# A change to a kernel

A Trainium2 kernel in raw Bass. Each change is traced through the code before it is run; then its result is given, and at the end why.

## The inputs

From the reference program:

~~~python
D_MODEL = 2048
BATCH = 1
SEQ = 256
DEPTH = 2
N_MIXERS = 4
WIDTH = D_MODEL
EPS = 1e-6
CONV_WIDTH = 31
HG_HEAD_DIM = 128
HG_HEADS = WIDTH // HG_HEAD_DIM
HG_CHUNK = 64
DA_HEAD_DIM = 128
DA_HEADS = WIDTH // (2 * DA_HEAD_DIM)
DA_V_DIM = 2 * DA_HEAD_DIM
ROPE_THETA = 500000.0
ROPE_DIM = DA_HEAD_DIM // 4
Q_BLOCK = 128
FN_GROUPS = 8
FN_GROUP_DIM = WIDTH // FN_GROUPS
N_CONV = len(range(0, DEPTH, N_MIXERS))
N_HGRN = len(range(1, DEPTH, N_MIXERS))
N_DIFF = len(range(2, DEPTH, N_MIXERS))
N_FNET = len(range(3, DEPTH, N_MIXERS))
DEPTH_2 = 1
NUM_MIXERS = 2
ATT_HEAD_DIM = 64
ATT_Q_HEADS = D_MODEL // ATT_HEAD_DIM
ATT_KV_HEADS = ATT_Q_HEADS // 8
ATT_GROUP = ATT_Q_HEADS // ATT_KV_HEADS
WINDOW = 128
ATT_BLOCK = WINDOW
ROPE_THETA_2 = 10000.0
QKV_WIDTH = (ATT_Q_HEADS + 2 * ATT_KV_HEADS) * ATT_HEAD_DIM
SSM_D_INNER = 2 * D_MODEL
SSM_HEAD_DIM = 64
SSM_HEADS = SSM_D_INNER // SSM_HEAD_DIM
SSM_GROUPS = 8
SSM_HEADS_PER_GROUP = SSM_HEADS // SSM_GROUPS
def setup_inputs(seed=0):
    out = dict(first_inputs(seed))
    for name, value in second_inputs(seed + 1).items():
        if name != "x":
            out[name + "_2"] = value
    return out
def setup_inputs(seed=0):
    import zlib
    import numpy as np
    out = dict(_drawn_inputs(seed))
    spreads = {}
    factors = {'conv_norm': 3.629,
     'conv_dw_b': 2.884,
     'conv_ln_g': 4.503,
     'conv_ln_b': 5.29,
     'hgrn_o_norm': 5.939,
     'mixer_norm_2': 8.0,
     'ffn_norm_2': 6.002,
     'attn_q_norm_2': 8.0,
     'attn_k_norm_2': 8.0,
     'attn_sinks_2': 41.104}
    for name, (base, spread) in spreads.items():
        noise = np.random.default_rng([zlib.crc32(name.encode()), seed]).standard_normal(out[name].shape)
        drawn = base * np.exp(spread * noise) if base else spread * noise
        out[name] = jnp.asarray(drawn.astype(out[name].dtype))
    for name, factor in factors.items():
        out[name] = (out[name] * factor).astype(out[name].dtype)
    return out
~~~

## The kernel

This version passes the check below. Parts that the changes do not touch are left out, as marked.

~~~python
from contextlib import ExitStack
import numpy as np
import concourse.bass as bass
from concourse import mybir
F32 = mybir.dt.float32
F32R = mybir.dt.float32r
I32 = mybir.dt.int32
ACT = mybir.ActivationFunctionType
ALU = mybir.AluOpType
AX = mybir.AxisListType
P = 128
D = 2048
S = 256
# ... lines 14 to 35 left out
QUARTER = P // 4
# ... lines 37 to 40 left out
ACT_TAKES = 4
# ... lines 42 to 65 left out
        self.last = {k: i for i, (k, c) in enumerate(self.seq) if c == chunks - 1}
# ... lines 67 to 100 left out
    def put(self, tick, step):
        self.setdefault(tick, []).append(step)
        return self
# ... lines 104 to 109 left out
def build(nc, t, out):
    ph = phases()
    ctx = ExitStack()
    with ctx:
        def sb(stack, name, shape, dt=F32):
            return stack.enter_context(nc.sbuf_tensor(name, shape, dt))
        def sem(name):
            return ctx.enter_context(nc.semaphore(name))
# ... lines 118 to 133 left out
        primed = sb(ctx, "align_turned", [P, 24])[:, 0:1]
        mix = ExitStack()
        more_s = ExitStack()
        E_more = sb(more_s, "E_more", [P, 2, 2, HPG, S])
        more_s.close()
        y_hi = sb(mix, "y_hi", [P, KT, S], F32R)
        ones = sb(mix, "ones", [P, P])
        lmask = sb(mix, "lmask", [P, len(LEVELS) + 2 - ACT_TAKES, QUARTER], I32)
        sb(mix, "align_masks", [P, (len(LEVELS) + 2 - ACT_TAKES) * QUARTER])
        wmask = sb(mix, "wmask", [P, 3 * P])
        inv_freq = sb(mix, "inv_freq", [P, HD // 2])
        onorm = sb(mix, "onorm", [P, P])
        qkn = sb(mix, "qkn", [P, 2, HD])
        sinks = sb(mix, "sinks", [P, QH])
        posi = sb(mix, "posi", [P, TB], I32)
        lbt = sb(mix, "lbt", [P, 2, 2, KT])
        lbj = sb(mix, "lbj", [P, 2, 2, HPG])
        cs = sb(mix, "cs", [P, 2, TB, HD // 2])
        sb(mix, "align_low", [P, 40])
        conv_s = ExitStack()
        y_lo = sb(conv_s, "y_lo", [P, KT, S], F32R)
        vpad = sb(conv_s, "vpad", [P, KT, VP])
        cy = sb(conv_s, "cy", [P, KT, S])
        szt = sb(conv_s, "szt", [P, KT, S])
        atok = sb(conv_s, "atok", [P, TB, GC])
        sg = sb(conv_s, "sg", [P, TB, GC])
        xT = szt
        sq = sb(conv_s, "sq", [P, TB, GC])
        ln_std = sb(conv_s, "ln_std", [P, S])
        ln_rstd = sb(conv_s, "ln_rstd", [P, S])
        conv_s.close()
        hs = ExitStack()
        o_all = sb(hs, "o_all", [P, 4, TB, GC])
        qtok = sb(hs, "qtok", [P, TB, GC])
        aftok = sb(hs, "aftok", [P, TB, GC])
        abtok = sb(hs, "abtok", [P, TB, GC])
        vtok = sb(hs, "vtok", [P, TB, GC])
        sz = sb(hs, "sz", [P, TB, GC])
        qT = sb(hs, "qT", [P, HPG, S])
        kf = sb(hs, "kf", [P, HPG, S])
        kb = sb(hs, "kb", [P, HPG, S])
        Bc = sb(hs, "Bc", [P, HPG, S])
        Xc = sb(hs, "Xc", [P, HPG, S])
        E = sb(hs, "E", [P, 2, 2, HPG, S])
        ST = sb(hs, "ST", [P, 2, HPG, 2, P])
        SB = sb(hs, "SB", [P, HPG, 2, QUARTER])
        sb(hs, "align_blocks", [P, HPG, 2, QUARTER])
        back = sb(hs, "back", [P, 2, HPG])
        ssh = sb(hs, "ssh", [P, 3, 2 * HPG])
        powers = sb(hs, "powers", [P, 2 * HPG])
        gate_rows = (aftok, abtok, qtok, sz)
        lf_back = qtok[:, :, :].rearrange("p a (b c) -> p (a b) c", c=S)
        hs.close()
        yl2 = ExitStack()
        hy_lo = sb(yl2, "hy_lo", [P, KT, S], F32R)
        apad = sb(yl2, "apad", [P, 5, TB, GC])
        PT = sb(yl2, "PT", [P, 8, 3 * P])
        kvtok = PT[:, :, :].rearrange("p a b -> p (a b)")[:, 0:TB * GC].rearrange("p (a b) -> p a b", a=TB)
        aq = sb(yl2, "aq", [P, TB, GC])
        vrows = apad[:, 3:5, :, :].rearrange("p a b (c d) -> p (a b c) d", d=KVH * HD)
        asq = apad[:, 0, :, :]
        ar = apad[:, 1, :, :]
        kdup = apad[:, 3, :, :].rearrange("p a (b c d) -> p a b c d", b=KVH, c=2)
        kT = sb(yl2, "kT", [P, KVH, S])
        aqT = sb(yl2, "aqT", [P, 4, S])
        sm = sb(yl2, "sm", [P, 9, 4 * P])
        rot = sb(yl2, "rot", [P, 2, 4, TB, HD // 2])
        ang = sb(yl2, "ang", [P, 3, TB, HD // 2])
        posf = sb(yl2, "posf", [P, TB])
        ast = sb(yl2, "ast", [P, 9, 16])
        yl2.close()
        mix.close()
        f_hi = sb(ctx, "f_hi", [P, FKT, S], F32R)
        f_lo = sb(ctx, "f_lo", [P, FKT, S], F32R)
        fq = sb(ctx, "fq", [P, TB, GC])
        fT = sb(ctx, "fT", [P, HPG, S])
        acc = ctx.enter_context(nc.psum_tensor("acc", [P, 2, TB, GC], F32))
        T = ctx.enter_context(nc.psum_tensor("T", [P, 4, 512], F32))
        T01 = T[:, 0:2, :]
        T23 = T[:, 2:4, :]
# ... lines 214 to 219 stand in the diff
        hi_ready, split_ready, chunk_used = sem("hi_ready"), sem("split_ready"), sem("chunk_used")
        pair_free = [sem("pair_free0"), sem("pair_free1")]
        small_in, table_in, x_in = sem("small_in"), sem("table_in"), [sem(f"x_in{k}") for k in range(4)]
        const_ready, feat_in, xT_in = sem("const_ready"), sem("feat_in"), [sem(f"xT_in{k}") for k in range(len(TURNED_PARTS))]
        half_hi = sem("half_hi")
        first_hi, first_lo = sem("first_hi"), sem("first_lo")
        norm0_in = sem("norm0_in")
        powers_in = sem("powers_in")
        lb_diff, lb_ready = sem("lb_diff"), sem("lb_ready")
        x_done = sem("x_done")
        n_sq, n_ms, n_std, n_rstd, n_q, n_M, n_T, n_hi, n_lo = (
            sem(f"norm_{s}") for s in ("sq", "ms", "std", "rstd", "quarters", "moved", "T", "hi", "lo"))
        c_a, c_sg, c_v, c_T, c_pad, c_tap = (sem(f"conv_{s}") for s in ("a", "sg", "v", "T", "pad", "tap"))
        c_zq = sem("ln_zquarters")
        c_msum, c_mcopy, c_vcopy, c_vfold = (sem(f"ln_{s}") for s in ("msum", "mcopy", "vcopy", "vfold"))
        c_z, c_zT, c_zc, c_mean, c_d, c_sq, c_var, c_std, c_n, c_act, c_g, c_hi, c_lo = (
            sem(f"ln_{s}") for s in ("z", "zT", "zc", "mean", "d", "sq", "var", "std", "n", "act", "g", "hi", "lo"))
        g_raw, g_q, g_M, g_act, g_lb, g_D, g_E, g_G, g_mm, g_S = (
            sem(f"hgrn_{s}") for s in ("raw", "quarters", "moved", "act", "lb", "D", "E", "G", "mm", "S"))
        g_sb, g_K = sem("hgrn_blocks"), sem("hgrn_keys")
        g_av, g_o, g_ss, g_std, g_on, g_zr, g_z, g_y, g_yT, g_hi, g_lo = (
            sem(f"hgrn_{s}") for s in ("av", "o", "ss", "std", "on", "zr", "z", "y", "yT", "yhi", "ylo"))
        a_cs, a_ang, a_ev, a_sq, a_ss, a_std, a_rp, a_T, a_cp = (
            sem(f"att_{s}") for s in ("cs", "ang", "ev", "sq", "ss", "std", "rope", "T", "cp"))
        a_s, a_sm, a_m, a_p, a_inv, a_n, a_pt, a_o, a_hi, a_lo = (
            sem(f"att_{s}") for s in ("s", "sm", "m", "p", "inv", "n", "pt", "o", "yhi", "ylo"))
        a_rows = sem("att_rows")
        def probabilities(h):
            return sm[:, h, P:2 * P], sm[:, h, 2 * P:4 * P]
        def mixed(i):
            return T[:, :, 2 * i * QUARTER:2 * (i + 1) * QUARTER]
        def by_quarters(t, kt):
            return t[:, kt, :].rearrange("p (b a i) -> p a b i", b=TB, a=4)
        def with_sink(h):
            s = sm[:, :, :].rearrange("p a b -> p (a b)")
            return s[:, 4 * P * h + P - 1:4 * P * h + 2 * P], s[:, 4 * P * h + 2 * P:4 * P * h + 4 * P + 1]
        f_g, f_q, f_M, f_h, f_l = (sem(f"ffn_{s}") for s in ("g", "quarters", "moved", "hi", "lo"))
        out_ready, out_done, half_done = sem("out_ready"), sem("out_done"), sem("half_done")
        def by_channel(t):
            return t.rearrange("p a (b c) -> p (a b) c", c=S)
        spare = vpad[:, :, :].rearrange("p a b -> p (a b)")[:, 0:2 * TB * GC].rearrange("p (z a b) -> p z a b", z=2, a=TB)
        x_quarters = (None, (atok[:, :, :], spare[:, 0, :, :]), 2 * (sm[:, 0:2, :],), (aq[:, :, :], kvtok))
        x_moved = (None, (by_channel(sq[:, :, :]), by_channel(spare[:, 1, :, :])), 2 * (by_channel(sm[:, 2:4, :]),), (by_channel(ar), by_channel(asq)))
        z_rows = (sg, sg, szt[:, 12:16, :].rearrange("p a b -> p (a b)").rearrange("p (a b) -> p a b", a=TB), atok)
        z_quarters = (None, spare[:, 0, :, :], sg, fg)
        def on_tensor(s):
            return 3 if s == 2 else 4
        def moved_buffers(s):
            return 1 if s == 2 else 2
        def groups_turned(s):
            return sum(on_tensor(i) for i in range(1, s))
        def x_turned(s, k, q):
            if k >= on_tensor(s):
                return T[:, q // 2, (q % 2) * S:(q % 2 + 1) * S]
            return x_moved[s][k % 2][:, q, :]
        def own_block(t, a, b):
            return t[a * QUARTER:(a + 1) * QUARTER, :, :].rearrange("p t (k b i) -> p t k b i", k=HPG, b=4)[:, :, :, b, :]
        def turned_block(t, a, b):
            return t[b * QUARTER:(b + 1) * QUARTER, :, :].rearrange("p k (t a i) -> p t k a i", t=TB, a=4)[:, :, :, a, :]
        def rounded(ap):
            return ap.bitcast(F32)
        def flat(ap):
            return ap.rearrange("p a b -> p (a b)")
        def norm_of(s, kt):
            return feat[:, kt, R_NORM0 + s:R_NORM0 + s + 1] if s else norm0[:, kt:kt + 1]
        def group_columns(k):
            return slice(k * GC, (k + 1) * GC)
        def slots(base, i):
            return base + i, i % SLOTS, base * (16 // SLOTS) + 16 * (i // SLOTS + 1)
        block = ctx.enter_context(nc.Block())
        @block.sync
        def _(sp):
            def turned_in(k):
                kt = slice(*TURNED_PARTS[k])
                sp.dma_start(xT[:, kt, :], t["x_turned"][k]).then_inc(xT_in[k], 16)
            def x_rows_in(k):
                sp.dma_start(x[:, :, group_columns(k)], t["x"].rearrange("a (b p) d -> p (a b) d", p=P)[:, :, group_columns(k)]
                             ).then_inc(x_in[k], 16)
            def features_in():
                sp.dma_start(feat[:, :, :], t["features"]).then_inc(feat_in, 16)
# ... lines 300 to 362 left out
        def _(pool):
            nc.gpsimd.memset(eps[:, 0:1], EPS).then_inc(const_ready, 1)
            nc.gpsimd.memset(eps[:, 1:2], LN_MIN).then_inc(const_ready, 1)
            nc.gpsimd.memset(ones[:, :], (QUARTER * D) ** -0.5).then_inc(const_ready, 1)
# ... lines 367 to 422 left out
            def v_rows():
                pool.wait_ge(a_ev, 1)
                pool.wait_ge(a_T, 1)
                for a in range(4):
                    for b in range(4):
                        nc.gpsimd.tensor_copy(vrows[a * QUARTER:(a + 1) * QUARTER, b::4, :], kvtok[b * QUARTER:(b + 1) * QUARTER, :, KVH * HD:])
# ... lines 429 to 467 left out
        def _(pe):
# ... lines 469 to 474 left out
            def warm():
                pe.wait_ge(const_ready, 3)
                for i in range(WARM):
                    nc.tensor.matmul(T[:, 0, 0:P], ones[:, :], ones[:, :], start=True, stop=True)
# ... lines 479 to 515 left out
                        nc.tensor.matmul(o, hi[:, kt, a], w_hi[:, slot, kk, :], start=c == 0 and kk == 0, stop=False)
                        nc.tensor.matmul(o, hi[:, kt, a], w_lo[:, slot, kk, :], start=False, stop=False)
                        last = nc.tensor.matmul(o, lo[:, kt, a], w_hi[:, slot, kk, :], start=False,
                                                stop=c == p.chunks - 1 and kk == CK - 1)
                        if ends and (kk, tb) == (1, 0):
                            last.then_inc(half_done, 1)
                        if (kk, tb) == (0, 1):
                            for f in (hooks or {}).get(i - 0.5, ()):
                                f()
                    last.then_inc(chunk_used, 1)
                    for f in (hooks or {}).get(i, ()):
                        f()
            def x_turn(name, s, free):
                def step(k):
                    pe.wait_ge(x_done, 4 * (s - 1) + k + 1)
                    pe.wait_ge(*free)
                    transposes(T01, x[:, :, group_columns(k)], n_T)
                at = Hooks()
                for k in range(on_tensor(s), 4):
                    at.put(ph[name].end(k) + 2, lambda k=k: step(k))
                return at
            def normed(s):
                if s == 0:
                    return lambda c: pe.wait_ge(first_lo, c + 1)
                return lambda c: pe.wait_ge(n_lo, 4 * (s - 1) + c // 2 + 1)
            warm()
            def v_turn(j):
                if is_first(j):
                    pe.wait_ge(small_in, 16)
                pe.wait_ge(c_v, j + 1)
                if not is_first(j):
                    pe.wait_ge(c_pad, 2 * j)
                transposes(T01, atok, c_T)
            def ab(j):
                if is_first(j):
                    stream("conv_ab", j, h_hi, h_lo, None, normed(0))
                else:
                    stream("conv_ab", j, h_hi, h_lo, Hooks().put((0.5, 1, 4)[j - 1], lambda: v_turn(j - 1)))
            for j in range(4):
                ab(j)
            def z_turn(k):
                pe.wait_ge(c_z, k + 1)
                if k == 0:
                    pe.wait_ge(c_pad, 8)
                else:
                    pe.wait_ge(c_zc, 2 * k)
                transposes(T01, sg, c_zT)
            def quarter(i):
                return slice(i * QUARTER, (i + 1) * QUARTER)
            def mean(q0, q1):
                pe.wait_ge(c_tap, q1 * GROUP_TAPS)
                for kt in range(4 * q0, 4 * q1):
                    last = nc.tensor.matmul(T[quarter(kt % 4), 3, 0:S], ones[:, 0:QUARTER], cy[:, kt, :], start=kt < 4, stop=kt >= KT - 4)
                last.then_inc(c_msum, 1)
            def fold_mean():
                pe.wait_ge(c_mcopy, 1)
                nc.tensor.matmul(T[:, 3, 0:S], ones[:, :], ln_std[:, :], start=True, stop=True).then_inc(c_mean, 1)
            def variance(q):
                pe.wait_ge(c_sq, q + 1)
                for i in range(4):
                    last = nc.tensor.matmul(T[quarter(i), 2, 0:S], ones[:, 0:QUARTER],
                                            (atok, fg, sq)[q % 3].rearrange("p a (b c) -> p (a b) c", c=S)[:, i, :],
                                            start=q == 0, stop=q == 3)
                last.then_inc(c_var, 1)
            def fold_variance():
                pe.wait_ge(c_vcopy, 1)
                nc.tensor.matmul(T[:, 2, 0:S], ones[:, :], ln_rstd[:, :], start=True, stop=True).then_inc(c_vfold, 1)
            at = Hooks().put(4, lambda: v_turn(3))
            for k in range(FIRST_MOVED):
                at.put(8 * k + 12, lambda k=k: z_turn(k))
            at.put(14, lambda: mean(0, 3)).put(23, lambda: mean(3, 4)).put(23.5, fold_mean)
            for q in range(4):
                at.put((25, 26, 26, 26)[q], lambda q=q: variance(q))
            at.put(27, fold_variance)
            stream("conv_z", 0, h_hi, h_lo, at)
            stream("conv_out", 0, y_hi, y_lo, None,
                   lambda c: pe.wait_ge(c_lo, c + 1))
            def level(j, s):
                pe.wait_ge(g_G, 9 * j + s + 1)
                if s == 0:
# ... lines 596 to 602 stand in the diff
                        if s == 1:
                            last = nc.tensor.matmul(T[:, h // 2, (h % 2) * S + b * P:(h % 2) * S + b * P + P],
                                                    e[:, 0, h, b * P:(b + 1) * P], e[:, 1, h, (1 - b) * P:(2 - b) * P],
                                                    start=True, stop=True)
                            continue
                        n = HB if s == 2 else QUARTER
                        for i in range(P // n):
# ... lines 610 to 616 stand in the diff
                for h in range(HPG):
                    v = lambda s: vtok[:, s, h * P:(h + 1) * P]
                    for tb in range(TB):
                        o = T[:, tb, h * P:(h + 1) * P]
                        if across:
                            last = nc.tensor.matmul(o, ST[:, 0, h, 1 - tb, :], v(1 - tb), start=h == 0, stop=False)
                        else:
                            last = nc.tensor.matmul(o, ST[:, 1, h, tb, :], v(tb), start=False, stop=h == HPG - 1)
                return last
            def av_across(j):
                pe.wait_ge(g_raw, 4 * j + 4)
                pe.wait_ge(g_S, 9 * j + 2)
                av_products(True)
            def av(j):
                pe.wait_ge(g_sb, j + 1)
                av_products(False).then_inc(g_av, 1)
# ... lines 633 to 639 stand in the diff
                    stream("hgrn", j, h_hi, h_lo, x_turn("conv_out", 1, (c_zc, 8)).later(32), normed(1))
                else:
                    stream("hgrn", j, h_hi, h_lo, process(j - 1))
            for j in range(4):
                qaai(j)
            def gated_turn(k):
                pe.wait_ge(g_y, k + 1)
                if k < 2:
                    pe.wait_ge(*((g_o, 8) if k else (g_S, 36)))
                else:
                    pe.wait_ge(g_lo, 2 * (k - 1))
                transposes(gate_banks(k), gate_rows[k], g_yT)
            at = process(3)
            for k in range(4):
                at.put(GATE_AT[k], lambda k=k: gated_turn(k))
            stream("hgrn_z", 0, h_hi, h_lo, at)
            stream("hgrn_out", 0, y_hi, hy_lo, at.later(32),
                   lambda c: pe.wait_ge(g_lo, 2 * (c // 2 + 1)))
            def k_turn():
                pe.wait_ge(a_rp, 1)
                for h in range(KVH):
                    for tb in range(TB):
                        last = nc.tensor.transpose(T[:, h // 2, (h % 2) * S + tb * P:(h % 2) * S + tb * P + P],
                                                   kdup[:, tb, h, :, :].rearrange("p a b -> p (a b)"), ident[:, :])
                last.then_inc(a_T, 1)
            def q_turn(g):
                pe.wait_ge(a_rp, g + 2)
                pe.wait_ge(a_cp, 2)
                if g:
                    pe.wait_ge(a_sm, 8 * g)
                if g > 1:
                    pe.wait_ge(a_lo, 4 * (g - 1))
                transposes(T01, ar, a_T)
            def scores(g, half):
                pe.wait_ge(a_cp, 2 * (g + 2))
                if half:
                    pe.wait_ge(a_sm, 8 * g + 4)
                for h in range(4 * half, 4 * half + 4, 2):
                    heads = [(a, slice(HD * (a % 2), HD * (a % 2) + HD)) for a in (h, h + 1)]
                    for tb in range(TB):
                        for i in range(4):
                            n, at = i * QUARTER, tb * P + i * QUARTER
                            keys = slice(n, n + 5 * QUARTER) if tb else slice(0, n + QUARTER)
                            for a, r in heads:
                                last = nc.tensor.matmul(T[n:n + QUARTER, a % 4, tb * P + keys.start:tb * P + keys.stop],
                                                        aqT[r, a // 2, at:at + QUARTER], kT[r, g, keys], start=True, stop=True)
                                if at + QUARTER == S:
                                    last.then_inc(a_s, 1)
            def mix_v(g):
                pe.wait_ge(a_rows, 1)
                pe.wait_ge(a_pt, 4 * g + 4)
                pe.wait_ge(a_sm, 8 * (min(g + 1, 3) + 1))
                if g:
                    pe.wait_ge(a_lo, 4 * g)
                for tb in range(TB):
                    for step in range(5):
                        for a in range(4):
                            blocks = range(4 + a, 4 + a + 5) if tb else range(a + 1)
                            if step >= len(blocks):
                                continue
                            b, r = blocks[step], slice(a * QUARTER, (a + 1) * QUARTER)
                            key = b if b < 4 else b - 4
                            for c in range(2):
                                o = T[c * HD:(c + 1) * HD, a, :].rearrange("p (i t q) -> p i t q", t=TB, q=QUARTER)[:, 0:4, tb, :]
                                w = PT[r, c:8:2, b * QUARTER:(b + 1) * QUARTER]
                                last = nc.tensor.matmul(o, vrows[r, key, g * HD:(g + 1) * HD], w, start=step == 0, stop=step == len(blocks) - 1)
                last.then_inc(a_o, 1)
            at = Hooks().put(14, k_turn)
            for g in range(4):
                e = 16 + 8 * g
                at.put(e + 4, lambda g=g: q_turn(g))
                at.put(e + 5, lambda g=g: scores(g, 0)).put(e + (7 if g == 1 else 6.5), lambda g=g: scores(g, 1))
                at.put(e + 16, lambda g=g: mix_v(g))
            stream("kv_q", 0, h_hi, h_lo, x_turn("hgrn_out", 2, (g_lo, 8)).later(32).with_(at), normed(2))
            last_x = x_turn("att_out", 3, (a_lo, 16))
            stream("att_out", 0, y_hi, hy_lo, at.later(40).with_(last_x), lambda c: pe.wait_ge(a_lo, 2 * (c + 1)))
            def gu(j):
                if is_first(j):
                    stream("gate_up", j, h_hi, h_lo, last_x.later(32), normed(3))
                else:
# ... lines 720 to 725 left out
        def _(act):
# ... lines 727 to 791 left out
            def pad_copy(j):
                act.wait_ge(c_T, j + 1)
                for b in range(2):
                    A(vpad[:, bass.ds(4 * j + 2 * b, 2), PAD:PAD + S], T[:, b, :].rearrange("p (a b) -> p a b", a=2),
# ... lines 796 to 827 left out
            def z_copy(k):
                act.wait_ge(c_zT, k + 1)
                for b in range(2):
                    A(szt[:, 4 * k + 2 * b:4 * k + 2 * b + 2, :].rearrange("p a b -> p (a b)"), T[:, b, :],
# ... lines 832 to 839 left out
            def mean_copy():
                act.wait_ge(c_msum, 2)
                A(ln_std[:, :], T[:, 3, 0:S], ACT.Copy).then_inc(c_mcopy, 1)
            def variance_copy():
                act.wait_ge(c_var, 4)
                A(ln_rstd[:, :], T[:, 2, 0:S], ACT.Copy).then_inc(c_vcopy, 1)
            def ln_root():
                act.wait_ge(c_vfold, 1)
                A(ln_std[:, :], T[:, 2, 0:S], ACT.Sqrt, bias=eps[:, 0:1]).then_inc(c_std, 1)
# ... lines 849 to 916 left out
            def take(j, s):
                act.wait_ge(g_mm, 9 * j + s + 1)
                if s == 0:
                    A(SB[:, :, :, :].rearrange("p a b c -> p (a b c)"), T[:, 2, 0:S], ACT.Copy).then_inc(g_S, 1)
                    return
                if s == 1:
                    if not is_first(j):
                        act.wait_ge(g_av, j)
                    A(ST[:, 0, :, :, :].rearrange("p a b c -> p (a b c)"), flat(T01), ACT.Copy).then_inc(g_S, 1)
                    return
                c = LEVELS[s - 2]
                ps = T[:, 2 + s % 2, 0:2 * HPG * c].rearrange("p (a c) -> p a c", c=c)
                for i in range(P // c):
                    r, o = slice(i * c, (i + 1) * c), (i ^ 1) * c
                    last = A(ST[r, 1, :, :, o:o + c].rearrange("p a b c -> p (a b) c"), ps[r, :, :], ACT.Copy)
                last.then_inc(g_S, 1)
            def blocks(j):
                act.wait_ge(g_S, 9 * j + 9)
                for i in range(4):
                    r = slice(i * QUARTER, (i + 1) * QUARTER)
# ... lines 937 to 943 left out
            def process(j):
# ... lines 945 to 947 left out
                at.put(11, lambda: take(j, 0)).put(12, lambda: cross_keys(j)).put(13, lambda: cross_queries(j))
                for s in range(1, 9):
                    if s > 1:
                        at.put(14 if s == 2 else 11 + 2 * s, lambda s=s: exp(j, s))
                    if s < ACT_TAKES:
                        at.put((15, 17, 20)[s - 1], lambda s=s: take(j, s))
# ... lines 954 to 998 left out
            def qk_copy(g):
                act.wait_ge(a_T, g + 2)
                dst = kT if g < 0 else aqT
                for b in range(2):
                    A(flat(dst[:, 2 * b:2 * b + 2, :]), T[:, b, :], ACT.Copy).then_inc(a_cp, 1)
# ... lines 1004 to 1048 left out
        def _(dve):
# ... lines 1050 to 1127 left out
            def taps(j):
                for i in range(GROUP_TAPS):
# ... lines 1130 to 1132 left out
                    y = T[:, 2, q * S:(q + 1) * S]
# ... lines 1134 to 1162 left out
            def centre():
                settle()
                dve.wait_ge(c_mean, 1)
                for q in range(4):
                    block = cy[:, 4 * q:4 * q + 4, :]
                    TT(block, block, T[:, 3, 0:S].unsqueeze(1).to_broadcast([P, 4, S]), ALU.subtract).then_inc(c_d, 1)
# ... lines 1169 to 1199 left out
            ln_scale(1)
            weight_low(left + 3)
            at = Hooks()
            for u in range(8):
                at.put((0, 1, 2, 3, 6, 7, 10, 11)[u], lambda u=u: ln_gate(u))
                if u > 1:
                    at.put((0, 1, 3, 4, 6, 7)[u - 2], lambda u=u: ln_scale(u))
                at.put((1, 2, 3, 4, 7, 8, 11, 12)[u], lambda u=u: ln_lo(u))
            at.put(5, lambda: z_turned(3))
            stream("conv_out", 0, at.with_(x_norm("conv_out", 1)))
            dve.wait_ge(lb_ready, 2)
            V.tensor_scalar(lbt[:, :, 0, :], lbt[:, :, 0, :], LN_MIN, None, ALU.max)
            settle()
            dve.wait_ge(table_in, 16 * 8)
            def bounds_of(j):
                if not is_first(j):
                    dve.wait_ge(g_act, 6 * j)
                V.tensor_copy(lbj[:, :, :, :], lbt[:, :, :, bass.ds(4 * j, 4)]).then_inc(g_lb, 1)
            def diagonal_f(j):
                dve.wait_ge(g_lb, j + 1)
                dve.wait_ge(g_act, 6 * j + 1)
                for h in range(HPG):
                    V.tensor_scalar(E[:, 1, 1, h, :], kf[:, h, :], lbj[:, 0, 1, h:h + 1], None, ALU.mult)
                settle()
            def diagonal_b(j):
                dve.wait_ge(g_act, 6 * j + 3)
                for h in range(HPG):
                    last = STT(out=E[:, 1, 1, h, :], in0=kb[:, h, :], scalar=lbj[:, 1, 1, h:h + 1],
                               in1=E[:, 1, 1, h, :], op0=ALU.mult, op1=ALU.add)
                last.then_inc(g_G, 1)
            def scan_f(j):
                dve.wait_ge(g_act, 6 * j + 2)
                for h in range(HPG):
                    V.tensor_tensor_scan(Bc[:, h, :], Bc[:, h, :], Bc[:, h, :], 0.0, ALU.add, ALU.bypass)
            def scan_b(j):
                dve.wait_ge(g_act, 6 * j + 4)
                lf = lf_back
                for h in range(HPG):
                    V.tensor_tensor_scan(Xc[:, h, 1:S], lf[:, h, 0:S - 1], lf[:, h, 0:S - 1], 0.0, ALU.add, ALU.bypass)
                V.memset(Xc[:, :, 0:1], 0.0)
                settle()
            def keys(j, d):
                dve.wait_ge(g_act, 6 * j + 5 + d)
                if d == 0:
                    TT(kf[:, :, :], kf[:, :, :], Bc[:, :, :], ALU.subtract)
                else:
                    TT(kb[:, :, :], kb[:, :, :], Xc[:, :, :], ALU.add)
                    V.tensor_scalar(back[:, 0, :], Bc[:, :, P - 1], -1.0, None, ALU.mult)
                    V.tensor_scalar(back[:, 1, :], Xc[:, :, P], -1.0, None, ALU.mult)
                    settle().then_inc(g_D, 1)
            def halves(a, c):
                v = a.rearrange("p h (b two c) -> p (h b) two c", two=2, c=c)
                return v[:, :, 0, :], v[:, :, 1, :]
            def bounds(c):
                n = HPG * S // (2 * c)
                f = halves(Bc[:, :, :], c)[0][:, :, c - 1:c]
                b = halves(Xc[:, :, :], c)[1][:, :, 0:1]
                return f.to_broadcast([P, n, c]), b.to_broadcast([P, n, c])
            def width(s):
                return LEVELS[s - 2]
            def diffs(j, s):
                e = operands(s)
                dve.wait_ge(g_mm, 9 * j + max(1, s - 3))
                c = width(s)
                rf, rb = bounds(c)
                fr, bl = halves(Bc[:, :, :], c)[1], halves(Xc[:, :, :], c)[0]
                kl, kr = halves(kf[:, :, :], c)[0], halves(kb[:, :, :], c)[1]
                gl, gr = halves(e[:, 0, :, :], c)
                ql, qr = halves(e[:, 1, :, :], c)
                TT(ql, rb, bl, ALU.subtract)
                TT(qr, fr, rf, ALU.subtract).then_inc(g_D, 1)
                TT(gl, rf, kl, ALU.add)
                TT(gr, kr, rb, ALU.subtract).then_inc(g_D, 1)
            def weigh(j, s):
                e = operands(s)
                dve.wait_ge(g_E, 8 * j + s)
                if s == 1:
                    dve.wait_ge(g_M, 3 * j + 3)
                TT(e[:, 1, :, :], e[:, 1, :, :], qT[:, :, :], ALU.mult).then_inc(g_G, 1)
            def take(j, s):
                settle()
                if s == ACT_TAKES:
                    dve.wait_ge(g_S, 9 * j + s)
                dve.wait_ge(g_mm, 9 * j + s + 1)
# ... lines 1284 to 1290 stand in the diff
                settle()
                V.tensor_scalar(ssh[:, 1, :], ssh[:, 0, :], 1.0 / P, EPS, ALU.mult, ALU.add).then_inc(g_ss, 1)
            def o_scale(j):
                dve.wait_ge(g_std, j + 1)
                e = E[:, 1, 0, :, :].rearrange("p a (b c) -> p (a b) c", c=P)
                TT(e, e, ssh[:, 2, :].unsqueeze(2).to_broadcast([P, 8, P]), ALU.mult)
                settle()
                TT(o_all[:, bass.ds(j, 1), :, :].rearrange("p z a (b c) -> p (z a b) c", c=P), e,
                   onorm[:, :].unsqueeze(1).to_broadcast([P, 8, P]), ALU.mult).then_inc(g_on, 1)
            def process(j, scale_later=0):
# ... lines 1301 to 1313 stand in the diff
            def quarters(j, i):
                dst, src = ((sz, aftok), (aftok, abtok), (abtok, qtok))[i]
                dve.wait_ge(g_raw, 4 * j + i + 1)
                if i == 0 and not is_first(j):
                    dve.wait_ge(g_M, 3 * j - 2)
                for tb in range(TB):
                    V.transpose(dst[:, tb, :], src[:, tb, :])
                settle().then_inc(g_q, 1)
            def qaai(j):
                at = x_norm("conv_out", 1).later(32) if is_first(j) else process(j - 1).with_(rest(j - 2))
                for i in range(3):
                    at.put((28, 30, 31)[i], lambda i=i: quarters(j, i))
                stream("hgrn", j, at)
            qaai(0)
            qaai(1)
            with dve.Fori(2, 4) as j:
                qaai(j)
            def gate(k):
                dve.wait_ge(g_on, k + 1)
                dve.wait_ge(*((g_zr, 4) if k == 3 else (g_z, k + 1)))
                TT(gate_rows[k][:, :, :], gate_rows[k][:, :, :], o_all[:, k, :, :], ALU.mult).then_inc(g_y, 1)
            def z_lo(k):
                for b in range(2):
                    dve.wait_ge(g_hi, 2 * k + b + 1)
                    kk = slice(4 * k + 2 * b, 4 * k + 2 * b + 2)
                    low(flat(hy_lo[:, kk, :]), gate_banks(k)[:, b, :], flat(y_hi[:, kk, :]), g_lo)
            at = Hooks().put(32, lambda: z_lo(0)).with_(process(3, 1)).with_(rest(2))
            for k in range(4):
                at.put((29, 30, 31, 35)[k], lambda k=k: gate(k))
                if k:
                    at.put(GATE_AT[k] + 4, lambda k=k: z_lo(k))
            stream("hgrn_z", 0, at)
            def angles():
                V.tensor_copy(posf[:, :], posi[:, :])
                settle()
                for tb in range(TB):
                    V.tensor_scalar(ang[:, 2, tb, :], inv_freq[:, :], posf[:, tb:tb + 1], None, ALU.mult)
                settle()
                a2 = ang[:, 2, :, :].rearrange("p a b -> p (a b)")
                c1 = 6.28125
                c2 = float(np.float32(TWO_PI - c1).view(np.uint32).__and__(np.uint32(0xFFFFF000)).view(np.float32))
                c3 = TWO_PI - c1 - c2
                magic = 1.5 * 2.0 ** 23
                for i, shift in enumerate((np.pi / 2, 0.0)):
                    a = ang[:, i, :, :].rearrange("p a b -> p (a b)")
                    turns = cs[:, i, :, :].rearrange("p a b -> p (a b)")
                    V.tensor_scalar(turns, a2, 1 / TWO_PI, shift / TWO_PI, ALU.mult, ALU.add)
                    settle()
                    V.tensor_scalar(turns, turns, magic, None, ALU.add)
                    settle()
                    V.tensor_scalar(turns, turns, magic, None, ALU.subtract)
                    settle()
                    STT(out=a, in0=turns, scalar=-c1, in1=a2, op0=ALU.mult, op1=ALU.add)
                    settle()
                    STT(out=a, in0=turns, scalar=-c2, in1=a, op0=ALU.mult, op1=ALU.add)
                    settle()
                    STT(out=a, in0=turns, scalar=-c3, in1=a, op0=ALU.mult, op1=ALU.add)
                    settle()
                    V.tensor_scalar(a, a, shift, None, ALU.add)
                    settle()
                    V.tensor_scalar(a, a, 3.1415925, -3.1415925, ALU.min, ALU.max)
                settle().then_inc(a_ang, 1)
            def rotations():
                V.tensor_scalar(sinks[:, :], sinks[:, :], -1.0, None, ALU.mult)
                dve.wait_ge(a_cs, 1)
                H2 = HD // 2
                for w in range(2):
                    for i, (f, half) in enumerate(((0, 0), (0, 1), (1, 1), (1, 0))):
                        STT(out=rot[:, w, i, :, :], in0=cs[:, f, :, :], scalar=-1.0 if w else HD ** -0.5,
                            in1=qkn[:, w, half * H2:(half + 1) * H2].unsqueeze(1).to_broadcast([P, TB, H2]), op0=ALU.mult, op1=ALU.mult)
                settle()
            stream("hgrn_out", 0, at.later(32).with_(x_norm("hgrn_out", 2)).put(15, angles).put(18, rotations))
            def sums(g):
                dve.wait_ge(a_sq, g + 2)
                nh = KVH if g < 0 else 8
                last = V.tensor_reduce(ast[:, 0, 0:TB * nh].rearrange("p (a b) -> p a b", a=TB),
                                       asq[:, :, 0:nh * HD].rearrange("p a (b c) -> p a b c", c=HD), AX.X, ALU.add)
                if g >= 0:
                    settle()
                    last = STT(out=ast[:, 1, :], in0=ast[:, 0, :], scalar=1.0 / HD, in1=eps[:, 0:1].to_broadcast([P, 16]), op0=ALU.mult, op1=ALU.add)
# ... lines 1394 to 1431 left out
            def masked(g, half):
# ... lines 1433 to 1435 left out
                for h in range(4 * half, 4 * half + 4):
                    dve.wait_ge(a_s, 8 * g + h + 1)
                    for tb, s in enumerate(probabilities(h)):
                        keys, r = slice(0, P) if tb == 0 else slice(P, 3 * P), 8 * tb + h
                        last = V.tensor_tensor_reduce(s, T[:, h % 4, keys], wmask[:, keys], ast[:, 8, r:r + 1], sinks[:, 8 * g + h:8 * g + h + 1],
# ... lines 1441 to 1510 left out
def constants():
    i = np.arange(P)
    k, q = i[:, None] % QUARTER, i[None, :QUARTER]
    levels = np.stack([(k // (2 * c) == q // (2 * c)) & (k // c != q // c) for c in LEVELS[ACT_TAKES - 2:]], 1).astype(np.int32)
# ... lines 1515 to 1543 left out
~~~

## The check

Each version is built for the chip and then run in the instruction-level simulator with its race detector on. The run must end, and the outputs must be finite and agree with the reference within bounds. A version can fail by a data race, a semaphore race, a deadlock, NaN or inf, wrong values, a read of memory that it has not written, or a refusal by the build. The simulator fills memory that was never written with NaN and refuses most reads of bytes that still belong to an earlier tile.

## Change 1, to the kernel above

~~~diff
--- before.py
+++ after.py
@@ -214,6 +214,8 @@
         def operands(s):
             b = (s - 1) % 4 if s else 1
             return (E_more if b >= 2 else E)[:, b % 2, :, :, :]
+        def level_at(s):
+            return S if s in (7, 8) else 0
         def gate_banks(k):
             return T01 if k % 2 else T23
         raw_in = [sem(f"raw_in{s}") for s in range(SLOTS)]
@@ -596,7 +598,7 @@
                     pe.wait_ge(g_M, 3 * j + 3)
                 if s >= 2:
                     pe.wait_ge(g_K, 7 * j + s - 1)
-                    pe.wait_ge(g_S, 9 * j + s - 1)
+                    pe.wait_ge(g_S, 9 * j + min(s, 6) - 1)
                 e = operands(s)
                 for h in range(HPG):
                     for b in range(2):
@@ -610,7 +612,7 @@
                             at = b * P + i * n
                             to = b * P + (i ^ 1) * n if s in (2, 3) else at
                             g, q = (e[:, 1, h, at:at + n], qT[:, h, to:to + n]) if s == 0 else (e[:, 0, h, at:at + n], e[:, 1, h, to:to + n])
-                            last = nc.tensor.matmul(T[i * n:(i + 1) * n, 2 + s % 2, (2 * h + b) * n:(2 * h + b + 1) * n],
+                            last = nc.tensor.matmul(T[i * n:(i + 1) * n, 2 + s % 2, level_at(s) + (2 * h + b) * n:level_at(s) + (2 * h + b + 1) * n],
                                                     g, q, start=True, stop=True)
                 last.then_inc(g_mm, 1)
             def av_products(across):
@@ -633,7 +635,7 @@
             def process(j):
                 at = Hooks().put(8, lambda: level(j, 0))
                 for s in range(1, 9):
-                    at.put(13 if s == 1 else 10 + 4 * (s // 2 + s % 2) if s > 2 else 14, lambda s=s: level(j, s))
+                    at.put(13 if s == 1 else (18 if s < 5 else 26) if s > 2 else 14, lambda s=s: level(j, s))
                 return at.put(26, lambda: av_across(j)).put(28, lambda: av(j))
             def qaai(j):
                 if is_first(j):
@@ -1284,7 +1286,7 @@
                 V.memset(none[:, :], 0.0)
                 V.copy_predicated(SB[:, :, :, :].rearrange("p a b c -> p (a b) c"),
                                   lmask[:, s - ACT_TAKES, :].unsqueeze(1).to_broadcast([P, 8, QUARTER]),
-                                  T[:, 2 + s % 2, 0:S].rearrange("p (a c) -> p a c", c=QUARTER)).then_inc(g_S, 1)
+                                  T[:, 2 + s % 2, level_at(s):level_at(s) + S].rearrange("p (a c) -> p a c", c=QUARTER)).then_inc(g_S, 1)
             def o_norm(j):
                 dve.wait_ge(g_o, 2 * (j + 1))
                 V.tensor_reduce(ssh[:, 0, :], E[:, 1, 1, :, :].rearrange("p a (b c) -> p (a b) c", c=P), AX.X, ALU.add)
@@ -1301,13 +1303,14 @@
                 at = Hooks().put(1, lambda: bounds_of(j)).put(3, lambda: diagonal_f(j)).put(5, lambda: scan_f(j)).put(6, lambda: diagonal_b(j)).put(9, lambda: scan_b(j))
                 at.put(10, lambda: keys(j, 0)).put(11, lambda: keys(j, 1)).put(12, lambda: diffs(j, 2))
                 for s in range(1, 9):
-                    if s > ACT_TAKES and s % 2:
+                    if s == 5:
                         for done in range(max(ACT_TAKES, s - 2), s):
                             at.put(11 + 2 * s, lambda done=done: take(j, done))
                     at.put(11 + 2 * s, lambda s=s: weigh(j, s))
                     if 2 <= s < 8:
                         at.put(12 + 2 * s, lambda s=s: diffs(j, s + 1))
-                at.put(29, lambda: take(j, 7)).put(29, lambda: take(j, 8))
+                for s in range(5, 9):
+                    at.put(29, lambda s=s: take(j, s))
                 return at.put(32, lambda: o_norm(j)).put(33 + scale_later, lambda: o_scale(j))
             def rest(j):
                 return Hooks() if isinstance(j, int) and j < 0 else process(j).later(32)
~~~

### Trace

1. The hunks in order.
- `level_at(s)` is a new helper giving column offset S=256 for s in (7, 8), else 0.
- PE `level`: the wait becomes `g_S >= 9*j + min(s, 6) - 1`, changing only s=7 and s=8.
- PE `level`: the output columns in bank `2 + s % 2` of T shift by `level_at(s)`.
- PE `process`: hooks of levels 5 and 6 move from 22 to 26. Levels 3 and 4 stay at 18, and 7 and 8 stay at 26.
- DVE `take`: the PSUM read shifts by `level_at(s)`.
- DVE `process`: takes 5 and 6 leave hook 25, and takes 5 to 8 all run at 29.

2. Hook arithmetic. Old PE formula: s=3,4 gives 10+4*2=18, s=5,6 gives 22, and s=7,8 gives 26. New: s=3,4 gives 18 and s=5..8 gives 26. s=1 stays at 13 and s=2 at 14. On DVE, s=5 gives `range(max(4, 3), 5)`, which is take 4 at hook 21, as before. The loop `range(5, 9)` adds 5, 6, 7, 8 at 29 in that order. Each take occurs once, so `g_S` still rises by 9 per j: ACT gives takes 0 to 3 and DVE gives takes 4 to 8.

3. Bounds. For s>=3, n is 32, so `(2*h+b)*n` tops out at 7*32+32=256. With offset 256 the end is 512, the last fp32 column of one bank. Level 7 uses bank 3, columns 256:512, and level 8 uses bank 2, columns 256:512. The DVE read `level_at(s):level_at(s)+S` names the same columns. Its reshape stays [P, 8, 32], matching SB and the mask. It is an fp32 read of one PSUM tensor by VectorE, which is legal. `level_at` is defined in build before either engine body uses it.

4. Could `start=True` of level 7 destroy the unread level 5 result in bank 3? The Trainium skill's PSUM page says the flag clears the written bits of the bank and quadrants, not the data. Every level product is one matmul with `start=True, stop=True`, so no open group loses its sum. The values of level 5 in columns 0:256 survive level 7, and those of level 6 survive level 8.

5. Waits for reuse of the bytes, j=0. Take s raises `g_S` to s+1.
- Level 5 waits `g_S>=4`, take 3 complete, so ACT has left bank 3.
- Level 6 waits 5, take 4 complete, so bank 2 columns 0:256 are free.
- Level 7 waits 5 rather than 6. Its bank held level 3 (taken) and now holds level 5 in the other half.
- Level 8 waits 5 rather than 7. Its columns 256:512 last held the upper half of level 2, which take 2 has read.

For j=2 the same values carry 18 more: 22, 23, 23, 23. For j=3 they carry 27. No byte is overwritten early.

6. Could this deadlock? Level 5 on PE at 26 needs weigh(5) at DVE 21, level 7 needs weigh(7) at 25, and level 8 needs weigh(8) at 27, which was already so. On DVE `diffs` waits on levels: diffs(8) at 26 needs `g_mm >= 9*j+5`, which is level 4 at PE 18. diffs(7) at 24 needs 9*j+4, level 3. None needs level 5 before PE 26. Level 7 needs take 4 at DVE 21, and take 4 needs level 4 at PE 18. Take 5 at 29 needs `g_mm >= 9*j+6`, which PE supplies in hook 26. No cycle appears in the printed waits.

7. Operand buffers. `operands` gives b=(s-1)%4, so s=8 shares with s=4 and s=7 with s=3. diffs(8) rewrites that buffer after `g_mm>=9*j+5`, level 4 complete, and diffs(7) after level 3. Delaying levels 5 and 6 leaves b=0 and b=1 live longer. Their next writers are `diagonal_f(j+1)` into `E[:, 1, 1]` and diffs(2) of the next j, behind take 8 in DVE order, and take 8 has waited `g_mm>=9*j+9`. That closes it.

8. SB is updated by four predicated copies back to back. `take` begins with `settle()`, so each follows the previous write. ACT `blocks` reads after `g_S >= 9*j+9`, all nine takes. Its reader is unaffected by the regrouping.

9. The next use of banks 2 and 3 after the takes: `av(j)` waits `g_sb >= j+1`, raised after `blocks`, so level 0 of j+1 on bank 2 follows take 8. `gated_turn(0)` on T23 waits `g_S` 36. Both hold.

10. Is DVE kept off a bank while PE writes it? The skill's PSUM page says a TensorE write with a VectorE read on one bank and quadrant is a collision even at disjoint columns. Before the change, level 7 waited for take 5 and level 8 for take 6, so each bank had one user. Now PE runs 5, 6, 7, 8 in a row. For j=0, level 7 (bank 3) needs `g_G>=8` and level 8 (bank 2) needs `g_G>=9`. DVE issues weigh(8), then reaches take 5:
- take 5 waits `g_mm>=6`, level 5 complete, and reads bank 3 columns 0:256 on all partitions. Level 7 completes only at `g_mm=8`.
- take 6 waits `g_mm>=7` and reads bank 2. Level 8 completes only at `g_mm=9`.

So the semaphores allow take 5 beside level 7, and take 6 beside level 8. Level 8 is the likelier partner: it cannot start until weigh(8), which is just ahead of these takes on DVE.

11. Does anything else order them? The new wait `min(s, 6) - 1` orders level 7 after take 4 only. `settle()` covers DVE itself. DVE's `stream` may wait on `chunk_used` between hooks 27 and 29. A wait for PE's chunk 27 would put hook 26's matmuls first, since they complete in order before that chunk's last one. That stream body and SLOTS are left out, so no such wait can be shown. `conv_out` shows DVE hook 1 supplying PE chunk 0 through `c_lo`, so PE may trail a DVE hook by at least two chunks. Hook 29 can thus demand chunk 27 at the most, and possibly less.

12. Would j=1, a middle trip or j=3 differ? The offsets are 9, 18 and 27 with the same gaps: take 5 at 9*j+6 against level 7 at 9*j+8. Every trip has the same two unordered pairs.

13. Weighing. Addresses, values, counts and progress all come out right, so wrong values or a hang look unlikely. The fault met first is the same-bank pair in step 10, which no printed wait closes. It depends on the hidden weight stream not ordering the engines, and on the detector judging by bank rather than by column. The forecast is a PSUM bank race between PE levels 7/8 and DVE takes 5/6, with a pass as the serious alternative.

Verdict before the run: it fails with a data race (chance of passing: 42 in 100).

### Result

The version failed with a data race.

~~~text
PsumBankConflict: PSUM bank conflict (core 0): DVE READ(T) and the earlier PE WRITE(T) both use PSUM bank 7, partitions 0-31, and nothing orders them: the earlier instruction is PE instruction #2545 and engine DVE is only synchronized with PE instructions through #2484.
Prior Instruction I-5045 :  PE Matmult out=[dt.float32@T_set+2016:[[2048, 32], [1, 32]]] in=[dt.float32@E_more_set+1920:[[4096, 128], [1, 32]], dt.float32@E_more_set+896:[[4096, 128], [1, 32]]] start_tensor_calc=True stop_tensor_calc=True tile_size=(128, 32) tile_position=(0, 0) 
Current Instruction I-15059 : DVE CopyPredicated out=[dt.float32@SB_set:[[256, 128], [1, 256]]] in=[dt.int32@lmask_set+32:[[160, 128], [0, 8], [1, 32]], dt.float32@T_set+1536:[[2048, 128], [1, 256]]]  update:S[hgrn_S]++1
~~~

## Trying a fix

Step 10 found this. T_set+2016 is bank 3, column 480: level 7's last block (PE #2545). lmask_set+32 marks take 5, reading T_set+1536; its wait reaches only PE #2484. Take 5 must wait for level 7, and take 6 for level 8; PE stays free.

~~~diff
--- before.py
+++ after.py
@@ -1283,5 +1283,5 @@
                 if s == ACT_TAKES:
                     dve.wait_ge(g_S, 9 * j + s)
-                dve.wait_ge(g_mm, 9 * j + s + 1)
+                dve.wait_ge(g_mm, 9 * j + (min(s + 3, 9) if s > ACT_TAKES else s + 1))
                 V.memset(none[:, :], 0.0)
                 V.copy_predicated(SB[:, :, :, :].rearrange("p a b c -> p (a b) c"),
~~~

Take 5 now waits for count 8 and takes 6 to 8 for count 9, so each bank's last writer is complete before DVE reads it. Levels 7 and 8 need only take 4 and weighs issued before hook 29, so no cycle is added; take 4 keeps count 5. The remaining risk is the simulator's treatment of level 5 and 6 data after a later start in the bank, or a conflict that the first stop hid. Chance of passing: 88 in 100.

The patched version passed the check.

The run confirms that this patch is enough for the check; the patched version was not run on a chip. It cures the fault and adds no needless order: take 5 waits for level 7, takes 6 to 8 for level 8. Take 5 may no longer overlap levels 6 and 7. "Levels 7 and 8 need only take 4 and weighs" is false: each also waits for `g_K`. The lines that raise `g_K` are left out, so that no cycle was added rests on the passing run.

## Why change 1 failed

Two engines may not use one bank and quadrant at once, even in disjoint columns: this is from the Trainium skill's PSUM page. Before the change, level 7's `g_S` wait of 9*j+6 held it behind take 5, and level 8's of 9*j+7 behind take 6. On a chip, an overlap gives `PSUM_COLLISION`, status 1004 and mostly wrong data for the reader; how often they overlap here is not known.

The trace in hindsight. Step 10 decided it, and step 12 rightly found the same gap in every trip.

Step 7 is false where it says "Their next writers are `diagonal_f(j+1)` into `E[:, 1, 1]` and diffs(2) of the next j". `o_scale(j)` writes `E[:, 1, 0]`, part of b=1, at DVE hook 33 of the same j (34 for j=3). It still follows take 8 on DVE. The step also names no writer for b=0, whose `E[:, 0, 1]` `weigh(j + 1, 1)` rewrites, again behind take 8 on DVE. `o_norm(j)` and `o_scale(j)` read `E[:, 1, 1]` and `E[:, 1, 0]` after waits on `g_o` and `g_std`, so left-out code probably refills them within the same j. The closing is therefore shown only for the printed DVE writers.

Step 11 rested on the left-out `stream` body. The message settles that doubt for take 5 and level 7: nothing in that body ordered them. The second pair, take 6 with level 8, is not named in the message; it is likely the same fault, and the patched version orders it too. No run tested that pair alone.

To carry over. When PSUM results are moved to separate halves of one bank so that a reuse wait can be loosened, check that accesses by two different engines to one quadrant of that bank are still ordered, whether they read or write. Disjoint columns do not remove the bank conflict.
